# A change to a kernel

A Trainium2 kernel in raw Bass. Each change is traced through the code before it is run; then its result is given, and at the end why.

## The inputs

From the reference program:

~~~python
D_MODEL = 1024
BATCH = 1
SEQ = 256
DEPTH = 1
A_HEADS = 4
A_HEAD_DIM = 128
A_WIDTH = A_HEADS * A_HEAD_DIM
A_CHUNK = 128
B_WIDTH = 512
B_KERNEL = 31
C_HEADS = 8
C_NOPE = 64
C_ROPE = 32
C_QK_DIM = C_NOPE + C_ROPE
C_VDIM = 64
C_Q_RANK = 384
C_KV_RANK = 256
Q_BLOCK = 128
ROPE_THETA = 10000.0
N_BRANCHES = 3
N_EXPERTS = 16
EXPERT_FF = 1536
CAPACITY_FACTOR = 2
EPS = 1e-6
IN_SIZES = (
    A_WIDTH,
    A_WIDTH,
    A_WIDTH,
    A_WIDTH,
    4 * A_HEADS,
    2 * B_WIDTH,
    C_Q_RANK,
    C_KV_RANK,
    C_ROPE,
    N_BRANCHES * D_MODEL,
)
IN_WIDTH = int(sum(IN_SIZES))
IN_OFFSETS = tuple(int(o) for o in np.cumsum(IN_SIZES)[:-1])
DEPTH_2 = 2
N_A = DEPTH_2 // 2
N_B = DEPTH_2 - N_A
CHUNK = 128
D_GATE = D_MODEL
N_GROUPS = 8
GROUP_DIM = D_GATE // N_GROUPS
N_HEADS = 8
HEAD_DIM = 64
V_DIM = 2 * HEAD_DIM
QK_WIDTH = N_HEADS * 2 * HEAD_DIM
V_WIDTH = N_HEADS * V_DIM
D_FF = int(math.ceil(8 * D_MODEL / 3 / 256) * 256)
_drawn_inputs = setup_inputs
def setup_inputs(seed=0):
    out = dict(first_inputs(seed))
    for name, value in second_inputs(seed + 1).items():
        if name != "x":
            out[name + "_2"] = value
    return out
def setup_inputs(seed=0):
    import zlib
    import numpy as np
    out = dict(_drawn_inputs(seed))
    spreads = {}
    factors = {'a_norm_g': 25.452,
     'conv_ln_g': 19.686,
     'conv_ln_b': 19.896,
     'cq_norm_g': 8.0,
     'ckv_norm_g': 8.0,
     'q_norm_g': 8.0,
     'k_norm_g': 5.775,
     'a_v_norm_2': 66.96,
     'b_norm_2': 11.618,
     'b_lambda_2': 6.084,
     'b_subln_2': 95.764,
     'conv_b': 3.9,
     'ffn_norm_g': 8.0,
     'a_b_sp_2': 23.208,
     'ffn_norm_2': 3.753,
     'a_norm_2': 6.074,
     'kv_norm_2': 2.894}
    for name, (base, spread) in spreads.items():
        noise = np.random.default_rng([zlib.crc32(name.encode()), seed]).standard_normal(out[name].shape)
        drawn = base * np.exp(spread * noise) if base else spread * noise
        out[name] = __import__('jax').numpy.asarray(drawn.astype(out[name].dtype))
    for name, factor in factors.items():
        out[name] = (out[name] * factor).astype(out[name].dtype)
    return out
~~~

## The kernel

This version passes the check below. Parts that the changes do not touch are left out, as marked.

~~~python
import math
from contextlib import ExitStack
import concourse.bass as bass
from concourse import mybir
F32 = mybir.dt.float32
F32R = mybir.dt.float32r
ALU = mybir.AluOpType
ACT = mybir.ActivationFunctionType
AX = mybir.AxisListType
P = 128
SEQ = 256
T = SEQ // P
D = 1024
DC = D // P
EPS = 1e-6
BANK = 512
# ... lines 17 to 36 left out
D_FF = 2816
# ... lines 38 to 63 left out
class Stream:
    def __init__(self, ctx, nc, name, ring, hi_bufs, lo_bufs, width=2048):
        self.width = width
        self.ring, self.slots, self.hi_bufs, self.lo_bufs = ring, ring.shape[1], hi_bufs, lo_bufs
        self.hi = self.lo = None
        self.landed = [ctx.enter_context(nc.semaphore(f"{name}_landed{i}")) for i in range(self.slots)]
        self.hi_ready = ctx.enter_context(nc.semaphore(f"{name}_hi_ready"))
        self.lo_pool = ctx.enter_context(nc.semaphore(f"{name}_lo_pool"))
        self.lo_dve = ctx.enter_context(nc.semaphore(f"{name}_lo_dve"))
        self.used = ctx.enter_context(nc.semaphore(f"{name}_used"))
        self.pieces, self.pitch, self.arrive, self.lows = [], [], [], []
        self.n_pool = self.n_dve = 0
        self.slot_sum = [0] * self.slots
    def place_halves(self, ctx, nc, name):
        self.hi = ctx.enter_context(nc.sbuf_tensor(f"{name}_whi", [P, self.hi_bufs, self.width], F32R))
        self.lo = ctx.enter_context(nc.sbuf_tensor(f"{name}_wlo", [P, self.lo_bufs, self.width], F32R))
    def add(self, pieces, by_dve=False, pitch=None):
# ... lines 81 to 97 left out
        for off, nk, n, src in self.pieces[g]:
# ... lines 99 to 103 left out
    def split_hi(self, act, g):
        if g >= len(self.pieces):
            return
        n = self.size(g)
        act.wait_ge(self.landed[g % self.slots], self.arrive[g])
        if g >= self.hi_bufs:
            act.wait_ge(self.used, g - self.hi_bufs + 1)
        act.activation(self.hi[:, g % self.hi_bufs, 0:n], self.ring[:, g % self.slots, 0:n],
                       ACT.Copy).then_inc(self.hi_ready, 1)
    def split_lo(self, eng, g):
        if g >= len(self.pieces):
            return
        n = self.size(g)
        eng.wait_ge(self.hi_ready, g + 1)
        if g >= self.lo_bufs and self.lo_bufs < self.hi_bufs:
            eng.wait_ge(self.used, g - self.lo_bufs + 1)
        eng.tensor_tensor(self.lo[:, g % self.lo_bufs, 0:n], self.ring[:, g % self.slots, 0:n],
                          self.hi[:, g % self.hi_bufs, 0:n].bitcast(F32),
                          ALU.subtract).then_inc(self.lows[g][0], 1)
# ... lines 123 to 127 left out
    pe.matmul(out, hi, whi, start=start, stop=False)
    pe.matmul(out, hi, wlo, start=False, stop=False)
    return pe.matmul(out, lo, whi, start=False, stop=stop)
def dense_granule(pe, st, g, outs, hi, lo, k0, n, first, last, turned=None, part=None):
    whi, wlo = st.views(g, n)
    nk = whi.shape[1]
    begin, end = part or (0, nk)
    if begin == 0:
        pe.wait_ge(*st.lows[g])
    for k in range(begin, end):
        if turned is not None:
            pe.wait_ge(turned[0], turned[1][k0 + k])
# ... lines 140 to 142 left out
    if end == nk:
        mm.then_inc(st.used, 1)
# ... lines 145 to 152 left out
    pool.tensor_tensor(m.rstd[:, :], m.meansq[:, :], m.half[:, 0:T], ALU.pow).then_inc(m.rstd_ready, 1)
def norm_pool_tile(pool, m, n, t):
    pool.wait_ge(m.sumsq_ready, T * n + t + 1)
# ... lines 156 to 163 stand in the diff
                mm = pe.transpose(m.ps[:, banks[b], cc * SEQ + t * P:cc * SEQ + (t + 1) * P],
                                  src[:, t, c * P:(c + 1) * P], m.ident)
        mm.then_inc(m.xturn_ps, 1)
def turned_ps(m, banks, c):
    return m.ps[:, banks[c // 2], (c % 2) * SEQ:(c % 2 + 1) * SEQ]
def norm_hi_act(act, m, n, banks, hi, gain, ready, base, some=range(DC)):
    for c in some:
        act.wait_ge(m.xturn_ps, (DC // 2) * n + c // 2 + 1)
        act.activation(hi[:, c, :], turned_ps(m, banks, c), ACT.Copy, scale=gain[:, c:c + 1]).then_inc(ready, 1)
def norm_lo_dve(dve, m, n, banks, hi, lo, gain, hi_ready, lo_ready, base, some=range(DC)):
    for c in some:
        dve.wait_ge(hi_ready, base + 2 * (c // 2) + 2)
        dve.scalar_tensor_tensor(lo[:, c, :], turned_ps(m, banks, c), gain[:, c:c + 1],
                                 hi[:, c, :].bitcast(F32), ALU.mult, ALU.subtract).then_inc(lo_ready, 1)
def chunks(w, k0, nk, n0, n):
    return w[k0 * P:(k0 + nk) * P, n0:n0 + n].rearrange("(k p) n -> p k n", p=P)
def col(m, name):
    a, n = COLS[name]
    return m.cols[:, a:a + n]
# ... lines 183 to 188 left out
def mixer(nc, m, I):
    with ExitStack() as ctx:
        def sb(name, shape, dt=F32):
            return ctx.enter_context(nc.sbuf_tensor("sb_" + name, shape, dt))
        def sem(name):
            return ctx.enter_context(nc.semaphore(name))
        ring = m.mid[:, :].rearrange("p (s n) -> p s n", s=6)
        st = Stream(ctx, nc, "mix", ring[:, :, :], 5, 5, GRAN)
        st.place_halves(ctx, nc, "mix")
        ps = m.ps
# ... lines 199 to 230 left out
        order = list(blocks)
        n_gran = len(st.pieces)
# ... lines 233 to 258 left out
        xhi, xlo = sb("xhi", [P, DC, SEQ], F32R), sb("xlo", [P, DC, SEQ], F32R)
# ... lines 260 to 293 left out
        turned = early(P, 2, 2, SEQ)
# ... lines 295 to 307 left out
        xhi_ready, xlo_ready = sem("xhi_ready"), sem("xlo_ready")
# ... lines 309 to 420 left out
        SA, SB, SC, SD = 4, 5, 6, 7
# ... lines 422 to 430 left out
        def _(sp):
            sp.dma_start(m.x[:, :, :], I["x"][0].rearrange("(t p) d -> p t d", p=P)).then_inc(x_in, 16)
            for g in range(n_gran):
                st.load(sp, g)
                if g == LOOK - 1:
                    first = P + 8
# ... lines 437 to 456 left out
        def _(act):
            first = P + 8
# ... lines 459 to 473 left out
            for what, v in steps:
                if what == "split":
                    st.split_hi(act, v)
                elif what == "evac" and v not in by_dve:
# ... lines 478 to 480 left out
                    if v in ("u0", "u1"):
                        c0 = int(v[1]) * half_w
                        for t in range(T):
                            act.activation(u[:, t, c0:c0 + half_w], ps[:, b[t], half_w:], ACT.Sigmoid,
                                           scale=m.rstd[:, t:t + 1]).then_inc(sig_ready, 1)
                    elif v in ("cq", "ckvg"):
# ... lines 487 to 492 left out
                        for t in range(T):
                            if v == "ckvg":
                                act.activation(amatT[:, t, 0:C_ROPE], ps[:, b[t], C_KVR:N_CKV], ACT.Square,
                                               scale=m.rstd[:, t:t + 1], accum_out=krss[:, t:t + 1])
                            ins = act.activation(dst[:, t, :], ps[:, b[t], 0:w], ACT.Copy, scale=m.rstd[:, t:t + 1])
                        ins.then_inc(z_act, 1)
                    elif v[:2] == "uq":
                        hs = slice(4 * int(v[2]), 4 * int(v[2]) + 4)
# ... lines 501 to 509 left out
                    elif v[:3] == "ukv":
                        hs = slice(4 * int(v[3]), 4 * int(v[3]) + 4)
# ... lines 512 to 543 left out
                elif what == "cturn":
                    for c in range(5):
                        act.wait_ge(cturn_ps, 1)
                        gain = (col(m, "cq")[:, c:c + 1] if c < 3 else col(m, "ckv")[:, c - 3:c - 2])
# ... lines 548 to 572 left out
                elif what == "m5":
                    act.wait_ge(hturn_ps, v + 1)
                    act.activation(yhi["a"][:, v, :], ps[:, SA, SEQ:2 * SEQ], ACT.Copy,
                                   scale=col(m, "a_norm")[:, v:v + 1]).then_inc(yahi, 1)
# ... lines 577 to 595 left out
                elif what == "b4":
                    act.wait_ge(bturn_ps, 1)
                    act.wait_ge(ctok_ps, 1)
                    for c in range(4):
                        act.activation(silu[:, c, :], ps[:, (SA, SB)[c // 2], (c % 2) * SEQ:(c % 2 + 1) * SEQ], ACT.Silu,
                                       bias=col(m, "ln_b")[:, c:c + 1],
                                       scale=col(m, "ln_g")[:, c:c + 1]).then_inc(silu_ready, 1)
# ... lines 603 to 607 left out
                elif what == "mturn":
                    for c in range(4 * v, 4 * v + 4):
                        act.wait_ge(mturn_ps, c // 2 + 1)
                        act.activation(xhi[:, c, :], turned_ps(m, [SA, SB, SC, SD], c), ACT.Copy,
                                       scale=0.5).then_inc(xhi_ready, 1)
# ... lines 613 to 1127 left out
NGU = 8
# ... lines 1129 to 1147 left out
def load_expert(sp, m, I, e, i, unit=None):
    w = I["w_e_gate"] if i < 4 else I["w_e_up"]
    r = (i % 4) * SLOT
    src = w[0, e, :, :].rearrange("(p k) n -> p (k n)", p=P)[:, r:r + SLOT]
    sp.dma_start(expert_unit(m, i if unit is None else unit), src).then_inc(m.e_landed[i], 16)
def load_pair(sp, m, I, e, i, spare=False):
    w = I["w_e_gate"] if i < 4 else I["w_e_up"]
    r = (i % 4) * SLOT
    src = w[0, e, :, :].rearrange("(p k) n -> p (k n)", p=P)[:, r:r + 2 * SLOT]
# ... lines 1157 to 1160 left out
    src = I["w_e_down"][0, e, :, :].rearrange("(j p b) n -> p j (b n)", b=FB, p=P)[:, :, b0 * D:(b0 + nb) * D]
# ... lines 1162 to 1165 left out
    src = I["w_e_down"][0, e, :, :].rearrange("(j p b) n -> p j (b n)", b=FB, p=P)[:, j, :]
    sp.dma_start(expert_unit(m, NGU + j), src).then_inc(m.e_landed[NGU + j // JP], 16)
def experts(nc, m, I, st):
    with ExitStack() as ctx:
        def sb(name, shape, dt=F32):
            return ctx.enter_context(nc.sbuf_tensor("sb_" + name, shape, dt))
        def sem(name):
            return ctx.enter_context(nc.semaphore(name))
        ps = m.ps
        J = P // CAP
        ACC = (0, 1, 2, 3)
# ... lines 1177 to 1188 left out
        at = CONSTS["causal"][0]
        xgs = m.consts[:, at:at + DC * CAP].rearrange("p (k c) -> p k c", k=DC)
        hotgs, sg, hs, hT, gs, ysb = m.hotgs, m.sg, m.sg, m.hT, m.gs, m.ysb
# ... lines 1192 to 1197 left out
        used, xgs_ready, hotgs_ready, g_ps, gs_ready, sg_ready, h_ready, hT_ps, hT_ready, y0_ps, y_act, y_dve, scattered = (
            sem(s) for s in ("e_used", "xgs_ready", "hotgs_ready", "g_ps", "gs_ready", "sg_ready", "h_ready", "hT_ps", "hT_ready",
                             "y0_ps", "y_act", "y_dve", "scattered"))
        gain = col(m, "ffn_pk")
# ... lines 1202 to 1412 left out
FW = 256
FN = D_FF // FW
FC = FW // P
def second_stream(m, ctx, nc, I):
    st = Stream(ctx, nc, "net", m.ring[:, :].rearrange("p (s n) -> p s n", n=2048), 3, 3)
    at = {}
    def dense(name, w, n0, by_dve=()):
        at[name] = [st.add([(0, 4, BANK, chunks(w, k, 4, n0, BANK))], k in by_dve) for k in (0, 4)]
    def ffn(l):
        gu, down = I["ffn_w_gu_2"][l], I["ffn_w_down_2"][l]
# ... lines 1423 to 1435 left out
    for h in range(2):
        dense(f"go{h}", I["a_w_out_2"][0], h * BANK)
    ffn(0)
    for h in range(2):
        for name, w, n0 in (("q", I["b_w_q_2"][0], 0), ("k", I["kv_w_2"], 0), ("w", I["kv_w_2"], D)):
            dense(f"{name}{h}", w, n0 + h * BANK, by_dve=(0, 4) if name + str(h) == "q0" or h == 1 and name != "q" else ())
    at["o0"], at["o1"] = [], []
    for k in (0, 4):
        for h in range(2):
# ... lines 1445 to 1450 stand in the diff
        dst = m.x[:, t, h * BANK:(h + 1) * BANK]
        ins = dve.tensor_tensor(dst, m.ps[:, banks[t], :], dst, ALU.add)
    if done is not None:
        ins.then_inc(done, 1)
def gmlp(nc, m, I, st, at, use):
    with ExitStack() as ctx:
        def sb(name, shape, dt=F32):
            return ctx.enter_context(nc.sbuf_tensor("sb_" + name, shape, dt))
        def sem(name):
            return ctx.enter_context(nc.semaphore(name))
        ps = m.ps
# ... lines 1462 to 1465 left out
        gain = room(NGU - 1)[:, D:]
        bst, bmv, bvar, brs = sb("g_bst", [P, T, 2, 6]), sb("g_bmv", [P, T, 2]), sb("g_bvar", [P, T]), sb("g_brs", [P, T])
        tmp = room(NGU + 3).rearrange("p (q t d) -> p q t d", q=G_GROUPS, t=T)
        wsp_in, gain_in, wsp_ready = sem("wsp_in"), sem("gain_in"), sem("wsp_ready")
        z_act, var_ready, rs_ready, v_ready, sp_ps, mix_ready, mixT_ps, mhi, mlo, out_read = (
            sem(s) for s in ("g_z_act", "g_var_ready", "g_rs_ready", "g_v_ready", "sp_ps", "g_mix_ready", "g_mixT_ps",
                             "g_mhi", "g_mlo", "g_out_read"))
        dve_step, tmp_ready = sem("g_dve_step"), sem("g_tmp_ready")
        xhi_ready, xlo_ready = sem("g_xhi_ready"), sem("g_xlo_ready")
        hT_ps, hT_ready, g_ps, gs_ready, y_ps, y_act, y_dve, sum_ps, x_act, x_dve = (
            sem(s) for s in ("g_hT_ps", "g_hT_ready", "g_g_ps", "g_gs_ready", "g_y_ps", "g_y_act", "g_y_dve", "g_sum_ps",
# ... lines 1477 to 1480 left out
        order = ["v0", "v1", "u0", "u1"]
        first = at["v0"][0]
        last = at["go1"][-1]
        look = 2
        NB = [4, 5, 6, 7]
        block = ctx.enter_context(nc.Block())
        def zb(i):
            return [2 * (i % 2) + t for t in range(T)]
# ... lines 1489 to 1497 left out
        def _(act):
            def high_half(half):
                for c in range(4 * half, 4 * half + 4):
                    act.wait_ge(mixT_ps, c // 2 + 1)
                    act.activation(m.xhi[:, c, :], turned_ps(m, [0, 1, 2, 3], c), ACT.Copy).then_inc(mhi, 1)
# ... lines 1503 to 1521 left out
            for i, name in enumerate(order):
                if i >= 1:
                    for g in at[name]:
                        st.split_hi(act, g + look)
                if i == 0:
                    act.wait_ge(m.rstd_ready, use + 1)
                if name == "u1":
                    high_half(0)
                act.wait_ge(st.used, at[name][-1] + 1)
                for t in range(T):
                    dst = (vt, ut)[i // 2][:, t, (i % 2) * BANK:(i % 2 + 1) * BANK]
                    act.activation(dst, ps[:, zb(i)[t], :], ACT.Gelu_apprx_tanh, scale=m.rstd[:, t:t + 1]).then_inc(z_act, 1)
            for i, g in enumerate(at["go0"] + at["go1"]):
                if i == 1:
# ... lines 1536 to 1541 stand in the diff
            pool.tensor_tensor(wsp[:, :, :], wsp[:, :, :],
                               const(m, "upto").unsqueeze(1).to_broadcast([P, G_GROUPS, P]), ALU.mult).then_inc(wsp_ready, 1)
            norm_pool(pool, m, use)
# ... lines 1545 to 1548 left out
            for g in range(at["go0"][0], last + 2):
                st.split_lo(pool, g)
        @block.tensor
        def _(pe):
# ... lines 1553 to 1572 left out
            for h in range(2):
                pe.wait_ge((y_act, y_dve)[h], 1)
                for t in range(T):
                    pe.matmul(ps[:, 2 * t + h, :], m.gs[:, t * P:(t + 1) * P], m.ysb[:, h * BANK:(h + 1) * BANK],
                              start=False, stop=True, skip_group_check=True).then_inc(sum_ps, 1)
# ... lines 1578 to 1593 left out
            def turn(half):
                pe.wait_ge(z_act, (3 + half) * T)
                for b in (2 * half, 2 * half + 1):
                    pe.wait_ge(mix_ready, 2 * b + 2)
                    for cc in range(2):
                        for t in range(T):
                            c = 2 * b + cc
                            mm = pe.transpose(ps[:, b, cc * SEQ + t * P:cc * SEQ + (t + 1) * P], ut[:, t, c * P:(c + 1) * P], m.ident)
                    mm.then_inc(mixT_ps, 1)
            for i, name in enumerate(order):
# ... lines 1604 to 1607 left out
                for j, g in enumerate(at[name]):
                    if i == 0:
                        dense_granule(pe, st, g, [ps[:, b, :] for b in zb(i)], m.xhi, m.xlo, 2 * j, BANK, j == 0, j == 3,
                                      (xlo_ready, range(1, DC + 1)))
                        continue
                    for part in ((0, 2), (2, 4)):
                        if name == "u1" and j == 1 and part[0]:
                            turn(0)
                        dense_granule(pe, st, g, [ps[:, b, :] for b in zb(i)], m.xhi, m.xlo, 4 * j, BANK, j == 0, j == 1,
# ... lines 1617 to 1622 stand in the diff
                        dense_granule(pe, st, g, [ps[:, 4 + 2 * h + t, :] for t in range(T)], m.xhi, m.xlo, 4 * j, BANK,
                                      j == 0, j == 1, (mlo, range(1, DC + 1)) if h == 0 else None, part)
        @block.vector
        def _(dve):
# ... lines 1627 to 1644 left out
            def low_half(half):
                for c in range(4 * half, 4 * half + 4):
                    dve.wait_ge(mhi, 2 * (c // 2) + 2)
                    dve.tensor_tensor(m.xlo[:, c, :], turned_ps(m, [0, 1, 2, 3], c), m.xhi[:, c, :].bitcast(F32),
                                      ALU.subtract).then_inc(mlo, 1)
# ... lines 1650 to 1667 left out
            for half in range(2):
                groups = range(4 * half, 4 * half + 4)
                for q in groups:
                    dve.wait_ge(sp_ps, q // 2 + 1)
                    dve.tensor_tensor(tmp[:, q, :, :], ps[:, 4 + q // 2, (q % 2) * SEQ:(q % 2 + 1) * SEQ].rearrange("p (t d) -> p t d", t=T),
                                      gain[:, q * P:(q + 1) * P].unsqueeze(1).to_broadcast([P, T, P]), ALU.mult).then_inc(tmp_ready, 1)
# ... lines 1674 to 1676 left out
                dve.wait_ge(tmp_ready, 4 * half + 4)
                for q in groups:
                    sl = slice(q * P, (q + 1) * P)
# ... lines 1680 to 1688 stand in the diff
        def sem(name):
            return ctx.enter_context(nc.semaphore(f"f{l}_" + name))
        ps = m.ps
        sg, ft = sb("sg", [P, T, FW]), sb("ft", [P, T, FW])
        ahi, alo = sb("ahi", [P, FC, SEQ], F32R), sb("alo", [P, FC, SEQ], F32R)
        zhi, zlo = sb("zhi", [P, FC, SEQ], F32R), sb("zlo", [P, FC, SEQ], F32R)
        xhi_ready, xlo_ready, silu_ready, ft_ready, turn_ps, ahi_ready, alo_ready, sums_ready, x_ready = (
            sem(s) for s in ("xhi_ready", "xlo_ready", "silu_ready", "ft_ready", "turn_ps", "ahi_ready", "alo_ready",
                             "sums_ready", "x_ready"))
        final = out is not None
        if final:
            gain_row, gain_in = sb("gain_row", [P, D]), sem("gain_in")
            y, halves, ends = sb("y", [P, T, D]), sb("halves", [P, T, 2]), sb("ends", [P, T, 2])
            half_sum, scaled, first_done, mean_done, end_ready, y_act, y_dve = (
                sem(s) for s in ("half_sum", "scaled", "first_done", "mean_done", "end_ready", "y_act", "y_dve"))
            dram = out[0].rearrange("(t p) d -> p t d", p=P)
# ... lines 1705 to 1712 stand in the diff
        def gu_banks(b):
            return (6, 7) if b == 1 else (4, 5)
        def turn_bank(b):
            return 0 if b == 0 else 6
        def shift(it, n):
            return 0 if isinstance(it, int) and it == 0 else it * n
        def w_hi(act, i, it):
            g = g0 + i
            n = st.size(g)
            act.wait_ge(st.landed[g % st.slots], shift(it, 16 * len(st.pieces[g])) + st.arrive[g])
            act.wait_ge(st.used, shift(it, ROUND) + (g - st.hi_bufs + 1))
            act.activation(st.hi[:, g % st.hi_bufs, 0:n], st.ring[:, g % st.slots, 0:n], ACT.Copy).then_inc(st.hi_ready, 1)
# ... lines 1725 to 1728 left out
        def w_lo(eng, i, it):
            g = g0 + i
            n = st.size(g)
            eng.wait_ge(st.hi_ready, shift(it, ROUND) + (g + 1))
            eng.tensor_tensor(st.lo[:, g % st.hi_bufs, 0:n], st.ring[:, g % st.slots, 0:n],
                              st.hi[:, g % st.hi_bufs, 0:n].bitcast(F32), ALU.subtract).then_inc(st.lows[g][0], 1)
        def lo_done(eng, i, it):
            s, n = st.lows[g0 + i]
            eng.wait_ge(s, shift(it, 2 * BLOCKS if by_dve(i) else BLOCKS) + n)
        def gu_index(b):
            return 0 if b == 0 else 2 + 3 * (b - 1)
        def down_index(b):
            return 4 + 3 * b if b < FN - 1 else n_gran - 1
        block = ctx.enter_context(nc.Block())
        @block.sync
        def _(sp):
# ... lines 1745 to 1750 left out
            def pieces(i, it):
# ... lines 1752 to 1764 left out
            for i in range(3 + ROUND * TURNS, n_gran):
                st.load(sp, g0 + i)
            for g in range(g0 + n_gran, min(g0 + n_gran + st.slots, len(st.pieces))):
                st.load(sp, g)
            if final:
                sp.dma_start(gain_row[:, :], I["final_norm_2"].partition_broadcast(P)).then_inc(gain_in, 16)
                for t in range(T):
                    sp.wait_ge(y_dve, t + 1)
                    sp.dma_start(dram[:, t, 0:BANK], y[:, t, 0:BANK]).then_inc(m.out_done, 16)
# ... lines 1774 to 1782 stand in the diff
                for r in range(0 if b else 1, 3 if b else 2):
                    if i + r + look < n_gran:
                        w_hi(act, i + r + look, it)
                    else:
                        st.split_hi(act, g0 + n_gran)
                    if r == 1:
                        act.wait_ge(st.used, shift(it, ROUND) + (g0 + i + 2))
                        for t in range(T):
                            act.activation(sg[:, t, :], ps[:, gu_banks(b)[t], 0:FW], ACT.Silu, scale=m.rstd[:, t:t + 1]).then_inc(silu_ready, 1)
                act.wait_ge(turn_ps, shift(it, BLOCKS) + (b + 1))
                hi = zhi if b == FN - 1 else ahi
                act.activation(hi[:, :, :].rearrange("p c s -> p (c s)"), ps[:, turn_bank(b), :], ACT.Copy).then_inc(ahi_ready, 1)
            act.wait_ge(m.rstd_ready, use + 1)
            for b in range(2):
                part(b, 0)
            with act.Fori(0, TURNS) as it:
# ... lines 1799 to 1805 stand in the diff
                        act.wait_ge(x_ready, 2 * t + h + 1)
                        act.activation(m.xs[:, t, h * BANK:(h + 1) * BANK], m.x[:, t, h * BANK:(h + 1) * BANK], ACT.Square,
                                       scale=float(D) ** -0.5, accum_out=halves[:, t, h:h + 1]).then_inc(half_sum, 1)
                    act.wait_ge(scaled, 2 * t + 2)
                    act.wait_ge(end_ready, t + 1)
                    act.activation(y[:, t, BANK:], y[:, t, BANK:], ACT.Copy, scale=ends[:, t, 1:2]).then_inc(y_act, 1)
# ... lines 1812 to 1814 left out
        def _(pool):
            norm_pool(pool, m, use)
            with pool.Fori(0, TURNS) as it:
                for r in range(ROUND):
                    if not by_dve(2 + look + r):
                        w_lo(pool, 2 + look + r, it)
            for i in range(2 + look + ROUND * TURNS, n_gran):
                if not by_dve(i):
                    w_lo(pool, i, 0)
            for g in range(g0 + n_gran, min(g0 + n_gran + look, len(st.pieces))):
                if st.lows[g][0] is st.lo_pool:
                    st.split_lo(pool, g)
            if final:
                for t in range(T):
                    pool.wait_ge(half_sum, 2 * t + 1)
                    pool.tensor_scalar(halves[:, t, 0:1], halves[:, t, 0:1], EPS, None, ALU.add).then_inc(first_done, 1)
                    pool.wait_ge(mean_done, t + 1)
# ... lines 1832 to 1838 stand in the diff
                    lo_done(pe, i, it)
                    whi, wlo = [x[:, (g0 + i) % st.hi_bufs, :].rearrange("p (a k n) -> p k a n", a=2, n=FW) for x in (st.hi, st.lo)]
# ... lines 1841 to 1870 stand in the diff
                    for t in range(T):
                        mm = pe.transpose(ps[:, turn_bank(b), c * SEQ + t * P:c * SEQ + (t + 1) * P], ft[:, t, c * P:(c + 1) * P], m.ident)
                mm.then_inc(turn_ps, 1)
            gate_up(0, 0)
            gate_up(1, 0, (0,))
            turn(0, 0)
            gate_up(1, 0, (1,))
            down(0, 0)
            turn(1, 0)
            with pe.Fori(0, TURNS) as it:
                for b in range(2, 2 + BLOCKS):
                    gate_up(b, it)
# ... lines 1883 to 1894 stand in the diff
                ahead = [i + r + look for r in range(3 if b else 0) if i + r + look < n_gran and by_dve(i + r + look)]
                for j in ahead:
                    if is_down(j):
                        w_lo(dve, j, it)
                for t in range(T):
                    dve.wait_ge(silu_ready, shift(it, T * BLOCKS) + (T * b + t + 1))
                    dve.scalar_tensor_tensor(ft[:, t, :], ps[:, gu_banks(b)[t], FW:], m.rstd[:, t:t + 1], sg[:, t, :], ALU.mult,
                                             ALU.mult).then_inc(ft_ready, 1)
                for j in ahead:
                    if not is_down(j):
                        w_lo(dve, j, it)
                dve.wait_ge(ahi_ready, shift(it, BLOCKS) + (b + 1))
                hi, lo = (zhi, zlo) if b == FN - 1 else (ahi, alo)
                dve.tensor_tensor(lo[:, :, :].rearrange("p c s -> p (c s)"), ps[:, turn_bank(b), :],
                                  hi[:, :, :].rearrange("p c s -> p (c s)").bitcast(F32), ALU.subtract).then_inc(alo_ready, 1)
            dve.wait_ge(m.rstd_ready, use + 1)
            for b in range(2):
                part(b, 0)
            with dve.Fori(0, TURNS) as it:
# ... lines 1914 to 1923 stand in the diff
                    else:
                        dve.wait_ge(st.used, g0 + n_gran)
                    dst = m.x[:, t, h * BANK:(h + 1) * BANK]
                    dve.tensor_tensor(dst, ps[:, ACC[2 * t + h], :], dst, ALU.add).then_inc(x_ready, 1)
                    if final:
# ... lines 1929 to 1936 left out
                            dve.tensor_tensor(ends[:, t, 0:1], halves[:, t, 0:1], halves[:, t, 1:2], ALU.add).then_inc(mean_done, 1)
                        if t == 1:
# ... lines 1939 to 1945 stand in the diff
        def sem(name):
            return ctx.enter_context(nc.semaphore(name))
        ps = m.ps
        khi, klo = sb("d_khi", [P, DC, SEQ], F32R), sb("d_klo", [P, DC, SEQ], F32R)
# ... lines 1950 to 1967 left out
        xhi_ready, xlo_ready, z_act, dist_in, lam_in, dve_step, pool_step = (
            sem(s) for s in ("d_xhi_ready", "d_xlo_ready", "d_z_act", "d_dist_in", "d_lam_in", "d_dve_step", "d_pool_step"))
        lsum_ready, lexp_ready, lam_ready = sem("lsum_ready"), sem("lexp_ready"), sem("lam_ready")
        bias_ready, qk_ps, qkT_ready, s_ps, mx_ready, e_ready, a_ready, aT_ps, aT_ready, o_ps, osum_ready, ors_ready, on_ready, oT_ps, ohi, olo = (
            sem(s) for s in ("bias_ready", "d_qk_ps", "d_qkT_ready", "s_ps", "d_mx_ready", "e_ready", "a_ready", "aT_ps",
                             "aT_ready", "o_ps", "osum_ready", "ors_ready", "on_ready", "oT_ps", "ohi", "olo"))
        order = ["q0", "k0", "w0", "q1", "k1", "w1"]
# ... lines 1975 to 1979 left out
        first, last = at["q0"][0], at["o1"][-1]
        look = 2
        NB = [4, 5, 6, 7]
        QK, S, AO = 4, (5, 6), 7
        SCALE = float(D_DIM) ** -0.5
# ... lines 1985 to 1987 left out
        def zb(name):
            i = order.index(name) if name in order else int(name[1])
            return [2 * (i % 2) + t for t in range(T)]
        def z_done(name):
            return T * (order.index(name) + 1)
        splits = [[8, 9], [10], [11], [12], [13], [14], [15], [16], []]
        @block.sync
        def _(sp):
            sp.dma_start(dist[:, :], I["c_late"][:, 0:3 * P]).then_inc(dist_in, 16)
            sp.dma_start(lam_in_[:, :], I["v_lam"]).then_inc(lam_in, 16)
            for g in range(first + st.slots, last + 1 + st.slots):
                st.load(sp, g)
        @block.scalar
        def _(act):
            def evac(name):
                act.wait_ge(st.used, at[name][-1] + 1)
# ... lines 2004 to 2016 stand in the diff
            for name in order[:3]:
                for g in at[name]:
                    if g > first:
                        st.split_hi(act, g + look)
                if name == order[0]:
                    act.wait_ge(m.rstd_ready, use + 1)
                evac(name)
            for s in range(D_HEADS + 1):
# ... lines 2025 to 2036 left out
                if s >= 1:
                    act.wait_ge(o_ps, s)
                    for t in range(T):
                        act.activation(on[:, t, :], ps[:, AO, t * P:(t + 1) * P], ACT.Square,
                                       scale=sm[:, (s - 1) % 2, 4 + t:5 + t], accum_out=ost[:, 0, t:t + 1]).then_inc(osum_ready, 1)
                if s < D_HEADS:
                    act.wait_ge(mx_ready, s + 1)
                    for i in range(2):
                        for t in range(T):
                            act.activation(e[:, i, spans[t]], e[:, i, spans[t]], ACT.Exp, bias=mx[:, 1, 2 * i + t:2 * i + t + 1],
                                           scale=SCALE, accum_out=sm[:, s % 2, 2 * i + t:2 * i + t + 1]).then_inc(e_ready, 1)
                if s >= 1:
                    act.wait_ge(oT_ps, s)
                    act.activation(yhi[:, s - 1, :], ps[:, AO, SEQ:], ACT.Copy, scale=sub[:, 0:1]).then_inc(ohi, 1)
# ... lines 2051 to 2077 left out
        def _(pe):
            def granule(name, j, part=None):
                if j == 0 and name[0] == "o":
                    pe.wait_ge(z_act, z_done(("k1", "w1")[int(name[1])]))
                elif j == 0 and order.index(name) >= 2:
                    pe.wait_ge(z_act, z_done(order[order.index(name) - 2]))
# ... lines 2084 to 2097 stand in the diff
                    if s >= 1:
                        pe.wait_ge(qkT_ready, s)
                    for a, src in ((0, qt), (1, kt)):
# ... lines 2101 to 2108 left out
                if fill[s][0] is not None:
# ... lines 2110 to 2130 left out
                granule(*fill[s][1])
# ... lines 2132 to 2136 left out
            for f in tail:
                granule(*f)
        @block.vector
        def _(dve):
            n_step = [0]
            def link(ins):
# ... lines 2143 to 2154 stand in the diff
                b = lam_in_[:, (2 * i + 1) * D_DIM:(2 * i + 2) * D_DIM]
                ins = dve.tensor_tensor_reduce(lamw[:, i * D_DIM:(i + 1) * D_DIM], a, b, 1.0, 0.0, ALU.mult, ALU.add, lam[:, i:i + 1])
            ins.then_inc(lsum_ready, 1)
            dve.wait_ge(lexp_ready, 1)
            link(dve.tensor_tensor(lam[:, 4:5], lam[:, 3:4], lam[:, 2:3], ALU.subtract))
            link(dve.tensor_scalar(lam[:, 5:6], lam[:, 4:5], -LAMBDA_INIT, None, ALU.add))
            dve.tensor_scalar(sub[:, :], col(m, "subln"), 1.0 - LAMBDA_INIT, None, ALU.mult).then_inc(lam_ready, 1)
            dve.wait_ge(lam_ready, 1)
            st.split_lo(dve, first + splits[0][0])
            for s in range(D_HEADS + 1):
# ... lines 2165 to 2188 left out
                if s >= 1:
                    dve.wait_ge(ohi, s)
                    dve.scalar_tensor_tensor(ylo[:, s - 1, :], ps[:, AO, SEQ:], sub[:, 0:1], yhi[:, s - 1, :].bitcast(F32),
# ... lines 2192 to 2199 stand in the diff
        def sb(name, shape, dt=F32):
            return ctx.enter_context(nc.sbuf_tensor("sb_" + name, shape, dt))
        def sem(name):
            return ctx.enter_context(nc.semaphore(name))
        m.ps = ctx.enter_context(nc.psum_tensor("ps", [P, 8, BANK], F32))
        m.x, m.xs = sb("x", [P, T, D]), sb("xs", [P, T, D])
        m.sumsq, m.meansq, m.rstd = sb("sumsq", [P, T]), sb("meansq", [P, T]), sb("rstd", [P, T])
        m.consts, m.cols, m.rows = sb("consts", [P, N_CONSTS]), sb("cols", [P, N_COLS]), sb("rows", [P, N_ROWS])
        m.ident, m.half = const(m, "ident"), const(m, "half")
        m.sumsq_ready, m.meansq_ready, m.rstd_ready = sem("sumsq_ready"), sem("meansq_ready"), sem("rstd_ready")
# ... lines 2210 to 2215 stand in the diff
        st, at = second_stream(m, ctx, nc, I)
        with ExitStack() as late:
            def room(name, *shape):
                return late.enter_context(nc.sbuf_tensor("sb_" + name, [P, *shape], F32, side="right"))
            with ExitStack() as first:
                m.ring2 = first.enter_context(nc.sbuf_tensor("sb_ring2", [P, RING2 * SLOT], F32))
                mixer(nc, m, I)
                m.spare = first.enter_context(nc.sbuf_tensor("sb_spare", [P, SPARES * SLOT], F32))
                m.e_ring = room("e_ring", (SPARE - RING - RING2 - MID) * SLOT)
                m.hotgs, m.sg, m.hT = room("hotgs", T, P // CAP, CAP), room("sg", FJ), room("hT", FB, P)
                a = CONSTS["anti"][0]
                m.gs, m.ysb = m.consts[:, a:a + SEQ], m.xs[:, 1, :]
                experts(nc, m, I, st)
# ... lines 2229 to 2237 stand in the diff
def constants():
    import numpy as np
# ... lines 2240 to 2244 left out
    turn = lambda y: y.reshape(T, P, 16).transpose(1, 0, 2).reshape(P, T * 16)
# ... lines 2246 to 2282 left out
    I = {n: nc.dram_tensor(n, a.shape, mybir.dt.from_np(a.dtype), kind="ExternalInput").ap() for n, a in arrays.items()}
# ... lines 2284 to 2286 left out
~~~

## The check

Each version is built for the chip and then run in the instruction-level simulator with its race detector on. The run must end, and the outputs must be finite and agree with the reference within bounds. A version can fail by a data race, a semaphore race, a deadlock, NaN or inf, wrong values, a read of memory that it has not written, or a refusal by the build. The simulator fills memory that was never written with NaN and refuses most reads of bytes that still belong to an earlier tile. The race detector takes semaphore waits and drains, with what follows from them, as order. Queue order serves between TensorE's matmuls and transposes, except in the row-tile case below; on another engine it does not order a compute instruction's write after an earlier compute instruction's read, whatever the distance. It also counts as data races, when nothing orders them, two engines on one PSUM bank and 32-partition quadrant, reads included; two matmuls from different row tiles of one tiling mode into one bank and quadrant; and two Pool instructions in which different Q7 cores both read or both write the same 16 partitions, the cores being counted from each operand's start partition. A wait on an engine's compute instruction covers its earlier compute instructions. Most reads of SBUF or PSUM bytes last written under another tensor's name are refused, padding included.

## Change 1, to the kernel above

~~~diff
--- before.py
+++ after.py
@@ -156,8 +156,8 @@
     pool.tensor_scalar(m.meansq[:, t:t + 1], m.sumsq[:, t:t + 1], 1.0 / D, EPS, ALU.mult, ALU.add).then_inc(m.meansq_ready, 1)
     pool.wait_ge(m.meansq_ready, n + t + 1)
     pool.tensor_tensor(m.rstd[:, t:t + 1], m.meansq[:, t:t + 1], m.half[:, 0:1], ALU.pow).then_inc(m.rstd_ready, 1)
-def turn_tokens(pe, m, src, banks):
-    for b in range(DC // 2):
+def turn_tokens(pe, m, src, banks, some=range(DC // 2)):
+    for b in some:
         for cc in range(2):
             for t in range(T):
                 c = 2 * b + cc
@@ -1445,6 +1445,7 @@
             at[f"o{h}"].append(st.add([(0, 4, BANK, chunks(I["b_w_o_2"][0], k, 4, h * BANK, BANK))], by_dve=True))
     ffn(1)
     return st, at
+LEAD, REST = range(0, 2), range(2, 4)
 def add_to_x(dve, m, st, at, name, banks, h, done=None):
     dve.wait_ge(st.used, at[name][-1] + 1)
     for t in range(T):
@@ -1536,6 +1537,7 @@
                     high_half(1)
                 if g + look <= last + 1:
                     st.split_hi(act, g + look)
+            norm_hi_act(act, m, use + 1, [0, 1, 2, 3], m.xhi, col(m, "ffn0"), m.hi_ready, 0, range(4))
         @block.gpsimd
         def _(pool):
             pool.wait_ge(wsp_in, 16)
@@ -1617,6 +1619,9 @@
                                       None, part)
             for h in range(2):
                 for j, g in enumerate(at[f"go{h}"]):
+                    if h == 1 and j == 1:
+                        pe.wait_ge(m.x_half, 1)
+                        turn_tokens(pe, m, m.x, [0, 1, 2, 3], LEAD)
                     for part in ((0, 3), (3, 4)):
                         if h == 0 and j == 0 and part[0]:
                             turn(1)
@@ -1680,9 +1685,9 @@
                     dve.scalar_tensor_tensor(ut[:, :, sl], tmp[:, q, :, :], col(m, "b_sp")[:, q:q + 1], ut[:, :, sl],
                                              ALU.add, ALU.mult).then_inc(mix_ready, 1)
             low_half(1)
-            for h in range(2):
-                add_to_x(dve, m, st, at, f"go{h}", [4 + 2 * h + t for t in range(T)], h)
-def swiglu(nc, m, I, st, at, l, use, out=None):
+            add_to_x(dve, m, st, at, "go0", [4, 5], 0, m.x_half)
+            norm_lo_dve(dve, m, use + 1, [0, 1, 2, 3], m.xhi, m.xlo, col(m, "ffn0"), m.hi_ready, m.lo_ready, 0, range(4))
+def swiglu(nc, m, I, st, at, l, use, base, led, finish, out=None):
     with ExitStack() as ctx:
         def sb(name, shape, dt=F32):
             return ctx.enter_context(nc.sbuf_tensor(f"sb_f{l}_" + name, shape, dt))
@@ -1705,8 +1710,8 @@
         g0 = at[f"ffn{l}"]
         n_gran = 3 * FN
         gain = col(m, f"ffn{l}")
-        ACC = (0, 1, 2, 3)
-        NB = list(ACC)
+        ACC = (0, 2, 1, 3)
+        NB = [0, 1, 2, 3]
         ROUND, BLOCKS = 6, 2
         TURNS = (FN - 3) // BLOCKS
         look = 2
@@ -1774,9 +1779,13 @@
                 sp.wait_ge(m.out_done, 32 * T)
         @block.scalar
         def _(act):
-            norm_hi_act(act, m, use, NB, m.xhi, gain, xhi_ready, 0)
-            for i in range(1, 1 + look):
+            if not led:
+                norm_hi_act(act, m, use, NB, m.xhi, gain, m.hi_ready, base, range(4))
+            w_hi(act, 1, 0)
+            norm_hi_act(act, m, use, NB, m.xhi, gain, m.hi_ready, base, range(4, DC))
+            for i in range(2, 1 + look):
                 w_hi(act, i, 0)
+            act.wait_ge(m.x_half, 2 * use - 4)
             norm_act(act, m, use)
             def part(b, it):
                 i = gu_index(b)
@@ -1799,7 +1808,8 @@
                 for b in range(2, 2 + BLOCKS):
                     part(b, it)
             part(FN - 1, 0)
-            st.split_hi(act, g0 + n_gran + 1)
+            if not final:
+                norm_hi_act(act, m, use + 1, [4, 5, 6, 7], m.xhi, col(m, "bq"), m.hi_ready, base + DC, range(4))
             if final:
                 for t in range(T):
                     for h in range(2):
@@ -1832,7 +1842,9 @@
                     pool.tensor_tensor(ends[:, t, 1:2], ends[:, t, 0:1], m.half[:, 0:1], ALU.pow).then_inc(end_ready, 1)
         @block.tensor
         def _(pe):
-            turn_tokens(pe, m, m.x, NB)
+            if not led:
+                pe.wait_ge(m.x_half, 2 * use - 5)
+                turn_tokens(pe, m, m.x, NB, LEAD)
             def gate_up(b, it, js=(0, 1)):
                 for j in js:
                     i = gu_index(b) + j
@@ -1841,30 +1853,52 @@
                     for k in range(4):
                         c = 4 * j + k
                         if b == 0:
-                            pe.wait_ge(xlo_ready, c + 1)
+                            if c == 2:
+                                pe.wait_ge(m.x_half, 2 * use - 4)
+                                turn_tokens(pe, m, m.x, NB, REST)
+                            pe.wait_ge(m.lo_ready, base + c + 1)
                         for t in range(T):
                             mm = three_products(pe, ps[:, gu_banks(b)[t], :], m.xhi[:, c, t * P:(t + 1) * P], m.xlo[:, c, t * P:(t + 1) * P],
                                                 whi[:, k, :, :], wlo[:, k, :, :], c == 0, c == DC - 1)
                     mm.then_inc(st.used, 1)
-            def down(b, it):
+            def weights_ready(b, it):
+                lo_done(pe, down_index(b), it)
+                pe.wait_ge(alo_ready, shift(it, BLOCKS) + (b + 1))
+            def one_sum(b, t, h):
                 i = down_index(b)
-                lo_done(pe, i, it)
-                pe.wait_ge(alo_ready, shift(it, BLOCKS) + (b + 1))
                 whi, wlo = [x[:, (g0 + i) % st.hi_bufs, :].rearrange("p (k n) -> p k n", n=D) for x in (st.hi, st.lo)]
                 hi, lo = (zhi, zlo) if b == FN - 1 else (ahi, alo)
+                hs = slice(h * BANK, (h + 1) * BANK)
+                out = ps[:, ACC[2 * t + h], :]
+                for k in range(FC):
+                    at_, al_ = hi[:, k, t * P:(t + 1) * P], lo[:, k, t * P:(t + 1) * P]
+                    for n, (a, w) in enumerate(((at_, whi), (at_, wlo), (al_, whi))):
+                        mm = pe.matmul(out, a, w[:, k, hs], start=b == 0 and k == 0 and n == 0, stop=True, skip_group_check=True)
+                return mm
+            def down(b, it):
+                weights_ready(b, it)
                 for t in range(T):
                     if b == FN - 2 and t == 1:
                         turn(FN - 1, 0)
                     for h in range(2):
-                        hs = slice(h * BANK, (h + 1) * BANK)
-                        for k in range(FC):
-                            at_, al_ = hi[:, k, t * P:(t + 1) * P], lo[:, k, t * P:(t + 1) * P]
-                            out = ps[:, ACC[2 * t + h], :]
-                            for n, (a, w) in enumerate(((at_, whi), (at_, wlo), (al_, whi))):
-                                mm = pe.matmul(out, a, w[:, k, hs], start=b == 0 and k == 0 and n == 0, stop=True, skip_group_check=True)
+                        mm = one_sum(b, t, h)
                         if b == FN - 1 and 2 * t + h < 3:
                             mm.then_inc(sums_ready, 1)
                 mm.then_inc(st.used, 1)
+            def last_downs():
+                weights_ready(FN - 2, 0)
+                one_sum(FN - 2, 0, 0)
+                one_sum(FN - 2, 1, 0)
+                turn(FN - 1, 0)
+                one_sum(FN - 2, 0, 1)
+                weights_ready(FN - 1, 0)
+                for t in range(T):
+                    one_sum(FN - 1, t, 0).then_inc(sums_ready, 1)
+                one_sum(FN - 2, 1, 1).then_inc(st.used, 1)
+                one_sum(FN - 1, 0, 1)
+                pe.wait_ge(m.x_half, use)
+                turn_tokens(pe, m, m.x, [4, 5, 6, 7], LEAD)
+                one_sum(FN - 1, 1, 1).then_inc(st.used, 1)
             def turn(b, it):
                 pe.wait_ge(ft_ready, shift(it, T * BLOCKS) + T * (b + 1))
                 for c in range(FC):
@@ -1883,12 +1917,19 @@
                     down(b - 1, it)
                     turn(b, it)
             gate_up(FN - 1, 0)
-            down(FN - 2, 0)
-            down(FN - 1, 0)
+            if final:
+                down(FN - 2, 0)
+                down(FN - 1, 0)
+            else:
+                last_downs()
         @block.vector
         def _(dve):
-            norm_lo_dve(dve, m, use, NB, m.xhi, m.xlo, gain, xhi_ready, xlo_ready, 0)
-            for i in range(1, 2 + look):
+            if not led:
+                norm_lo_dve(dve, m, use, NB, m.xhi, m.xlo, gain, m.hi_ready, m.lo_ready, base, range(4))
+            finish(dve)
+            w_lo(dve, 1, 0)
+            norm_lo_dve(dve, m, use, NB, m.xhi, m.xlo, gain, m.hi_ready, m.lo_ready, base, range(4, DC))
+            for i in range(2, 2 + look):
                 w_lo(dve, i, 0)
             def part(b, it):
                 i = gu_index(b)
@@ -1914,10 +1955,14 @@
                 for b in range(2, 2 + BLOCKS):
                     part(b, it)
             part(FN - 1, 0)
-            for g in range(g0 + n_gran, min(g0 + n_gran + look, len(st.pieces))):
-                if st.lows[g][0] is st.lo_dve:
-                    st.split_lo(dve, g)
-            for t in range(T):
+            if not final:
+                st.split_lo(dve, g0 + n_gran)
+                for t in range(T):
+                    dve.wait_ge(sums_ready, t + 1)
+                    ins = dve.tensor_tensor(m.x[:, t, 0:BANK], ps[:, ACC[2 * t], :], m.x[:, t, 0:BANK], ALU.add)
+                ins.then_inc(m.x_half, 1)
+                norm_lo_dve(dve, m, use + 1, [4, 5, 6, 7], m.xhi, m.xlo, col(m, "bq"), m.hi_ready, m.lo_ready, base + DC, range(4))
+            for t in range(T) if final else ():
                 for h in range(2):
                     if 2 * t + h < 3:
                         dve.wait_ge(sums_ready, 2 * t + h + 1)
@@ -1939,7 +1984,7 @@
                             dve.wait_ge(scaled, 2 * h + 1)
                             dve.wait_ge(end_ready, h + 1)
                             dve.tensor_scalar(y[:, h, 0:BANK], y[:, h, 0:BANK], ends[:, h, 1:2], None, ALU.mult).then_inc(y_dve, 1)
-def diff_attention(nc, m, I, st, at, use):
+def diff_attention(nc, m, I, st, at, use, base, finish):
     with ExitStack() as ctx:
         def sb(name, shape, dt=F32):
             return ctx.enter_context(nc.sbuf_tensor("sb_" + name, shape, dt))
@@ -2004,13 +2049,15 @@
                 for t in range(T):
                     dst = {"q": qt, "k": kt, "w": vt}[name[0]][:, t, int(name[1]) * BANK:(int(name[1]) + 1) * BANK]
                     act.activation(dst, ps[:, zb(name)[t], :], ACT.Copy, scale=m.rstd[:, t:t + 1]).then_inc(z_act, 1)
-            for b in range(4):
+            st.split_hi(act, first + 1)
+            for b in (2, 3, 0, 1):
                 act.wait_ge(m.xturn_ps, 4 * use + b + 1)
-                for hi, name in ((m.xhi, "bq"), (khi, "kv")):
+                for hi, name in ((m.xhi, "bq"), (khi, "kv")) if b >= 2 else ((khi, "kv"),):
                     for c in (2 * b, 2 * b + 1):
                         act.activation(hi[:, c, :], turned_ps(m, NB, c), ACT.Copy,
-                                       scale=col(m, name)[:, c:c + 1]).then_inc(xhi_ready, 1)
+                                       scale=col(m, name)[:, c:c + 1]).then_inc(m.hi_ready, 1)
             st.split_hi(act, first + look)
+            act.wait_ge(m.x_half, use)
             norm_act(act, m, use)
             act.wait_ge(lsum_ready, 1)
             act.activation(lam[:, 2:4], lam[:, 0:2], ACT.Exp).then_inc(lexp_ready, 1)
@@ -2084,14 +2131,18 @@
                 if name[0] == "o":
                     pe.wait_ge(olo, 4 * j + (part[1] if part else 4))
                 hi, lo = {"q": (m.xhi, m.xlo), "o": (yhi, ylo)}.get(name[0], (khi, klo))
-                turned = {"q0": (xlo_ready, [4 * (c // 2) + c % 2 + 1 for c in range(DC)]),
-                          "k0": (xlo_ready, [4 * (c // 2) + c % 2 + 3 for c in range(DC)])}.get(name)
+                turned = {"q0": (m.lo_ready, [base + n for n in (1, 2, 3, 4, 5, 6, 9, 10)]),
+                          "k0": (m.lo_ready, [base + n for n in (13, 14, 15, 16, 7, 8, 11, 12)])}.get(name)
                 dense_granule(pe, st, at[name][j], [ps[:, b, :] for b in zb(name)], hi, lo, 4 * j, BANK, j == 0, j == 1, turned, part)
-            turn_tokens(pe, m, m.x, NB)
-            for name in order[:3]:
+            granule("q0", 0, (0, 2))
+            pe.wait_ge(m.x_half, use)
+            turn_tokens(pe, m, m.x, NB, REST)
+            granule("q0", 0, (2, 4))
+            granule("q0", 1)
+            for name in order[1:3]:
                 for j in range(2):
                     granule(name, j)
-            pe.wait_ge(xlo_ready, 2 * DC)
+            pe.wait_ge(m.lo_ready, base + 2 * DC)
             for s in range(D_HEADS + 1):
                 if s < D_HEADS:
                     pe.wait_ge(z_act, z_done("k1" if s >= 4 else "k0"))
@@ -2143,12 +2194,14 @@
                 n_step[0] += 1
                 ins.then_inc(dve_step, 1)
                 dve.wait_ge(dve_step, n_step[0])
-            for b in range(4):
-                dve.wait_ge(xhi_ready, 4 * b + 4)
-                for hi, lo, name in ((m.xhi, m.xlo, "bq"), (khi, klo, "kv")):
+            finish(dve)
+            st.split_lo(dve, first + 1)
+            for b, n in ((2, 8), (3, 12), (0, 14), (1, 16)):
+                dve.wait_ge(m.hi_ready, base + n)
+                for hi, lo, name in ((m.xhi, m.xlo, "bq"), (khi, klo, "kv")) if b >= 2 else ((khi, klo, "kv"),):
                     for c in (2 * b, 2 * b + 1):
                         dve.scalar_tensor_tensor(lo[:, c, :], turned_ps(m, NB, c), col(m, name)[:, c:c + 1],
-                                                 hi[:, c, :].bitcast(F32), ALU.mult, ALU.subtract).then_inc(xlo_ready, 1)
+                                                 hi[:, c, :].bitcast(F32), ALU.mult, ALU.subtract).then_inc(m.lo_ready, 1)
             dve.wait_ge(lam_in, 16)
             for i in range(2):
                 a = lam_in_[:, 2 * i * D_DIM:(2 * i + 1) * D_DIM]
@@ -2192,8 +2245,7 @@
                                              ALU.mult, ALU.subtract).then_inc(olo, 1)
                 for g in splits[s] if s >= 1 else splits[0][1:]:
                     st.split_lo(dve, first + g)
-            for h in range(2):
-                add_to_x(dve, m, st, at, f"o{h}", zb(f"o{h}"), h)
+            add_to_x(dve, m, st, at, "o0", zb("o0"), 0, m.x_half)
 def program(nc, I, out):
     m = Shared()
     with ExitStack() as ctx:
@@ -2210,6 +2262,7 @@
         m.wr, m.wr_in, m.logits_ps = sb("wr", [P, DC, N_EXP]), sem("wr_in"), sem("logits_ps")
         m.sumsq2, m.warm = sb("sumsq2", [P, 2, T]), sb("warm", [P, 1])
         m.xturn_ps, m.out_done = sem("xturn_ps"), sem("out_done")
+        m.x_half, m.hi_ready, m.lo_ready = sem("x_half"), sem("hi_ready"), sem("lo_ready")
         m.ring = sb("ring", [P, RING * SLOT])
         m.e_landed = [sem(f"e_landed{i}") for i in range(NS)]
         m.mid = sb("mid", [P, MID * SLOT])
@@ -2229,9 +2282,18 @@
             m.xhi, m.xlo = sb("xhi2", [P, DC, SEQ], F32R), sb("xlo2", [P, DC, SEQ], F32R)
             st.place_halves(ctx, nc, "net")
             gmlp(nc, m, I, st, at, 2)
-        swiglu(nc, m, I, st, at, 0, 3)
-        diff_attention(nc, m, I, st, at, 4)
-        swiglu(nc, m, I, st, at, 1, 5, out)
+        def after_gmlp(dve):
+            add_to_x(dve, m, st, at, "go1", [6, 7], 1, m.x_half)
+        def after_ffn(dve):
+            dve.wait_ge(st.used, at["ffn0"] + 3 * FN)
+            for t in range(T):
+                ins = dve.tensor_tensor(m.x[:, t, BANK:], m.ps[:, 2 + t, :], m.x[:, t, BANK:], ALU.add)
+            ins.then_inc(m.x_half, 1)
+        def after_attention(dve):
+            add_to_x(dve, m, st, at, "o1", [2, 3], 1, m.x_half)
+        swiglu(nc, m, I, st, at, 0, 3, 0, True, after_gmlp)
+        diff_attention(nc, m, I, st, at, 4, DC, after_ffn)
+        swiglu(nc, m, I, st, at, 1, 5, 3 * DC, False, after_attention, out)
 _INS = ["x", "w_in", "w_a_out", "w_b_out", "w_uq", "w_ukv", "w_c_out", "w_out", "w_router", "w_e_gate", "w_e_up",
         "w_e_down", "a_w_in_2", "a_v_norm_2", "a_w_out_2", "ffn_w_gu_2", "ffn_w_down_2", "kv_w_2",
         "b_w_q_2", "b_w_o_2", "final_norm_2"]
~~~

### Trace

1. Hunks in order.
- `turn_tokens` gains `some`; `LEAD, REST` cover token-turn banks 0-1 and 2-3, that is x columns 0-511 and 512-1023.
- gmlp ACT: `norm_hi_act` for chunks 0-3 into `m.xhi`, on `m.hi_ready`.
- gmlp PE: wait `m.x_half` 1 and LEAD turn into banks 0, 1 before go1's second granule.
- gmlp DVE: adds only go0, then low halves 0-3; go1's add moves to `finish`.
- swiglu: new arguments; `ACC = (0, 2, 1, 3)`; ACT, PE and DVE starts reordered around `x_half`; `down` split into `weights_ready`/`one_sum`; `last_downs` for the non-final call; its end prepares the attention's first four chunks from banks 4, 5.
- diff_attention: order (2, 3, 0, 1), new `lo_ready` lists, split of `first + 1` moved in, o1's add moved out.
- program: three semaphores, three finish functions, bases 0, 8, 24.

2. `x_half` count. Incrementers, all DVE: gmlp go0 (1), `after_gmlp` (2), ffn0 half 0 (3), `after_ffn` (4), o0 (5), `after_attention` (6). Waits: gmlp PE 1; swiglu use 3, `2 * use - 4` = 2; `last_downs` `use` = 3; attention `use` = 4; swiglu use 5, `2 * use - 5` = 5 and `2 * use - 4` = 6. Each value names the intended add, and one in-order engine makes all of them. In each add loop only the second tile's instruction increments, which covers the first.

3. `xturn_ps`. Each bank of a turn adds 1, four per norm. After uses 0-2 it stands at 12. LEAD in gmlp gives 13, 14; `norm_hi_act` with n = 3 waits 13, 14. REST gives 15, 16. LEAD in `last_downs` gives 17, 18 (n = 4), attention REST 19, 20; attention ACT waits `4 * use + b + 1` = 19, 20, 17, 18. Use 5 gives 21-24. The counts agree.

4. gmlp: does the new `m.xhi[:, 0:4]` overwrite go1's operand? go1 j = 0 reads chunks 0-3, j = 1 reads 4-7. The turn is issued after j = 0's matmuls, and the Trainium skill's TensorE page says matmuls complete in program order, so `xturn_ps` 13 proves those reads ended. `m.xlo` follows through `hi_ready`. Closed.
Banks 0, 1 held the mixed transposes, read by `high_half` and `low_half`. DVE increments `x_half` after `low_half(1)`, which waited on `mhi` from ACT, so both readers are done before PE writes. go1 accumulates in 6, 7 and go0's add reads 4, 5: other banks.
Can this hang? PE waits for go0's add, which waits `used` through go0's last granule, already issued. ACT's `high_half(1)` is in its split loop ahead of the new call. No cycle.

5. swiglu use 3 (`led`). The first granule was split by gmlp (`g + look <= last + 1`, pool `range(..., last + 2)`). PE computes c = 0, 1 on `lo_ready` 1, 2, then at c = 2 waits `x_half` 2 and turns REST into banks 2, 3. DVE runs `finish` first, reading 6, 7. `gate_up(0)` uses 4, 5; `gate_up(1)` uses 6, 7 and is issued after the `x_half` 2 wait. No bank conflict.
ACT: `w_hi(1)`, chunks 4-7, `w_hi(2)`; DVE: `w_lo(1)`, chunks 4-7, `w_lo` 2 and 3. Granule 3's high half comes in ACT's `part(0)` at r = 1 after `used >= g0 + 1`, which needs only granule 0, whose c = 0-3 are ready. No cycle. `norm_act` reads all of x only after `x_half` 2.
Down's first write to banks 0-3 comes after PE's waits `lo_ready` 8 and, for turn 0's readers of bank 0, `alo_ready` 1, so both engines have left those banks; turn 0 in bank 0 follows the `lo_ready` 8 wait.

6. `ACC`: sums [t, h] go to 0, 2, 1, 3, so half 0 is in banks 0, 1 and half 1 in 2, 3. `ps[:, ACC[2 * t]]` reads 0, 1; `after_ffn` reads `2 + t`. The final path indexes `ACC[2 * t + h]`. Consistent.

7. `last_downs`, FN = 11. Down indices 31 and 32. Sums (9,0,0), (9,1,0), turn 10 into bank 6, (9,0,1), then (10,0,0) and (10,1,0) with `sums_ready` 1, 2. All eight pairs occur once: (9,1,1), (10,0,1), (10,1,1) follow. Each sum stays in its own bank and `start` is only for b = 0, so ordering does not clear a partial sum.
DVE reads banks 0, 1 after `sums_ready`; PE afterwards writes only 3, 2, 4, 5, 3. Turn 10's bank 6 was read for b = 9 before `alo_ready` 10, which `weights_ready(9)` awaited. Banks 4, 5 were gate-up 10's; their readers ended by `ft_ready` 22, awaited in `turn(10)`.
`used` reaches g0 + 32 at (9,1,1), the last reader of granule 31, and g0 + 33 at the end.

8. Does PE's wait `x_half` 3 close a cycle? DVE first does `split_lo(g0 + 33)`, needing ACT's `split_hi(g0 + 33)`: `gu_index(10)` = 29, r = 2 gives 33, not below `n_gran`, so it is issued there. It waits `used >= g0 + 31`, met by `gate_up(10)`. DVE then needs only `sums_ready`, issued before PE's wait. Closed.
`m.x` half 0 is written after DVE's `rstd_ready` wait, which follows ACT's squares through Pool. `m.xhi` 0-3 is rewritten after LEAD, issued after `gate_up(10)`'s reads.

9. Removed splits. ACT's `g0 + n_gran + 1` reappears as `first + 1` in attention, DVE's too; q0 is `by_dve` for both granules, so both belong to DVE. `split_hi(first + 1)` waits `used >= first - 1` = g0 + 32: the slot's earlier granule 31 is finished. For the final call both were empty, since no granules follow.

10. Attention counters, base 8. ffn0's end leaves `hi_ready` and `lo_ready` at base + 4. ACT adds 4 at b = 2, 4 at b = 3, 2 at b = 0, 2 at b = 1: DVE's waits 8, 12, 14, 16 match. DVE's lows: xlo 4, 5 are 5, 6; klo 4, 5 are 7, 8; xlo 6, 7 are 9, 10; klo 6, 7 are 11, 12; klo 0-3 are 13-16. The q0 and k0 lists match element by element. The total of 16 gives 24 = `3 * DC`, the last base.
Banks: q0 in 0, 1 after half 0's add; REST into 6, 7; k0 in 2, 3 only after `x_half` 4, behind `after_ffn`'s reads. DVE enters a bank only when ACT's reads of it are counted. Attention writes 4-7 after `lo_ready` 24. q0's part (0, 2) leaves `used` alone until part (2, 4), where `end == nk`.

11. swiglu use 5, not led: o0 in banks 0, 1, o1 in 2, 3. LEAD waits `x_half` 5, REST waits 6 after `after_attention` read 2, 3. DVE's `norm_lo` 0-3 depends on LEAD only, then `finish`; no cycle. `lo_ready` 25-32 matches `base + c + 1`.

12. Operands are the old kinds: DVE adds one PSUM and one SBUF input, and ACT scales by [P, 1] columns. New buffers: none. Three semaphores are added against the 256 on the core, of which some are reserved; the running total cannot be formed from the printed lines.

13. Weighing: no fault found. The riskiest access is the early rewrite of `m.xhi`/`m.xlo` chunks 0-3 during go1, closed by the turn being issued after go1's first granule and by `act.wait_ge(m.xturn_ps, ...)`. The next is the bank reuse in `last_downs`, closed by `ft_ready` and `sums_ready`. Left-out lines and the semaphore total are the remaining doubt. The version is expected to pass.

Verdict before the run: it passes the check (chance of passing: 87 in 100).

### Result

The version passed the check. It also gave the right result on a Trainium2 chip.

## Why change 1 passed

A near version failed with a data race:

~~~text
PsumBankConflict: PSUM bank conflict (core 0): PE WRITE(ps) and the earlier DVE READ(ps) both use PSUM bank 1, partitions 0-31, and nothing orders them: the earlier instruction is DVE instruction #657 and engine PE is only synchronized with DVE instructions through #656.
Prior Instruction I-6455 : DVE TensorTensor wait:S[net_used]>=47 out=[dt.float32@sb_x_set+512:[[2048, 128], [1, 512]]] in=[dt.float32@ps_set+512:[[4096, 128], [1, 512]], dt.float32@sb_x_set+512:[[2048, 128], [1, 512]]] op=AluOpType.add 
[cut]
~~~

From that version to this one:

~~~diff
--- before.py
+++ after.py
@@ -1711,6 +1711,6 @@
         n_gran = 3 * FN
         gain = col(m, f"ffn{l}")
-        ACC = (0, 1, 2, 3)
-        NB = list(ACC)
+        ACC = (0, 2, 1, 3)
+        NB = [0, 1, 2, 3]
         ROUND, BLOCKS = 6, 2
         TURNS = (FN - 3) // BLOCKS
@@ -2288,5 +2288,5 @@
             dve.wait_ge(st.used, at["ffn0"] + 3 * FN)
             for t in range(T):
-                ins = dve.tensor_tensor(m.x[:, t, BANK:], m.ps[:, 2 * t + 1, :], m.x[:, t, BANK:], ALU.add)
+                ins = dve.tensor_tensor(m.x[:, t, BANK:], m.ps[:, 2 + t, :], m.x[:, t, BANK:], ALU.add)
             ins.then_inc(m.x_half, 1)
         def after_attention(dve):
~~~

The riskiest place is the join of ffn0 and attention. `granule("q0", 0, (0, 2))` is issued before `pe.wait_ge(m.x_half, use)`, and `zb("q0")` is [0, 1]. `after_ffn`, run as attention's `finish`, may still be reading ffn0's half-1 sums.

The near version had `ACC = (0, 1, 2, 3)` and read `m.ps[:, 2 * t + 1, :]`, so half 1 lay in banks 1 and 3. The message names DVE #657, waiting `net_used>=47`, reading ps+512 (bank 1) and writing x+512. That fits `after_ffn` at t = 0: 47 is `at["ffn0"] + 3 * FN`, 14 + 33. PE was ordered only through #656. The PE instruction is cut; it is likely q0's first matmul for t = 1.

`ACC = (0, 2, 1, 3)` puts half 0 in banks 0 and 1 and half 1 in 2 and 3, read with `2 + t`. q0 therefore overwrites only banks whose adds PE has already awaited (`x_half` 3 in `last_downs`). k0 takes 2 and 3 after the `x_half` 4 wait, the increment of `after_ffn`.

The deciding rule, two engines on one PSUM bank and quadrant needing order, is in the message and on the Trainium skill's PSUM page. The chip run gave the right result; no chip run of the near version is shown.

The trace in hindsight. The forecast was right. Steps 6 and 10 decided it: half 1 "in 2, 3", q0 "in 0, 1 after half 0's add", k0 "only after `x_half` 4, behind `after_ffn`'s reads".

Step 10 is false where it says "Attention writes 4-7 after `lo_ready` 24": `turn_tokens(pe, m, m.x, NB, REST)` writes banks 6 and 7 earlier, right after the `x_half` 4 wait; the same step itself puts REST "into 6, 7". The later attention writes stand partly in left-out lines.

Step 13 ranked the gmlp rewrite and `last_downs` above the q0 overlap that the near version broke, though step 10 had closed that overlap. The pass settles step 12's open semaphore total for the build.

To carry over. When matmuls of a next stage are moved ahead of the wait for the previous stage's last PSUM read, list the banks each early matmul writes and the banks the delayed add reads; where the two share a 32-partition quadrant and nothing else orders them, the banks must be disjoint, including through any index table such as `ACC`.
